# A change to a kernel

A Trainium2 kernel in raw Bass. Each change is traced through the code before it is run; then its result is given, and at the end why.

## The inputs

From the reference program:

~~~python
D_MODEL = 1024
BATCH = 1
SEQ = 512
DEPTH = 2
DEC_BATCH = 1
DEC_SEQ = 32
PAST_LEN = 256
CHUNK = 64
Q_BLOCK = 128
N_HEADS = 8
HEAD_DIM = 64
V_DIM = 2 * HEAD_DIM
ATTN_QK = N_HEADS * HEAD_DIM
ATTN_V = N_HEADS * V_DIM
D_LRU = D_MODEL
LRU_BLOCKS = 16
LRU_BW = D_LRU // LRU_BLOCKS
CONV_W = 4
LRU_C = 8.0
D_FF = 4 * D_MODEL
EPS = 1e-6
NEG = -1e30
IN_SIZES = (ATTN_QK, ATTN_QK, ATTN_QK, ATTN_QK, ATTN_V, D_LRU, D_LRU, D_MODEL, D_MODEL)
D_IN = 4 * ATTN_QK + ATTN_V + 2 * D_LRU + 2 * D_MODEL
kernel_name = "hybrid_diffattn_rglru_streaming_step"
_drawn_inputs = setup_inputs
def setup_inputs(seed: int = 0) -> dict:
    key = jax.random.key(seed)
    ks = jax.random.split(key, 32)
    f32 = jnp.float32
    nrm = lambda k, s, sc: jax.random.normal(k, s, f32) * sc
    gain = lambda k, s: 1.0 + 0.05 * jax.random.normal(k, s, f32)
    u = jax.random.uniform(ks[20], (DEPTH, D_LRU), f32, 0.9, 0.999)
    a_base = u ** (1.0 / LRU_C)
    lru_lambda = jnp.log(a_base) - jnp.log1p(-a_base)
    return {
        'x_prompt': nrm(ks[0], (BATCH, SEQ, D_MODEL), 1.0),
        'x_sample': nrm(ks[1], (DEC_BATCH, DEC_SEQ, D_MODEL), 1.0),
        'cache_k': nrm(ks[2], (DEPTH, DEC_BATCH, PAST_LEN, 2 * N_HEADS, HEAD_DIM), 1.0),
        'cache_v': nrm(ks[3], (DEPTH, DEC_BATCH, PAST_LEN, N_HEADS, V_DIM), 1.0),
        'state_conv': nrm(ks[4], (DEPTH, DEC_BATCH, CONV_W - 1, D_LRU), 1.0),
        'state_lru': nrm(ks[5], (DEPTH, DEC_BATCH, D_LRU), 0.5),
        'w_in': nrm(ks[6], (DEPTH, D_MODEL, D_IN), D_MODEL ** -0.5),
        'lambda_q1': nrm(ks[7], (DEPTH, HEAD_DIM), 0.1),
        'lambda_k1': nrm(ks[8], (DEPTH, HEAD_DIM), 0.1),
        'lambda_q2': nrm(ks[9], (DEPTH, HEAD_DIM), 0.1),
        'lambda_k2': nrm(ks[10], (DEPTH, HEAD_DIM), 0.1),
        'g_sub': gain(ks[11], (DEPTH, V_DIM)),
        'conv_w': nrm(ks[12], (DEPTH, CONV_W, D_LRU), CONV_W ** -0.5),
        'conv_b': nrm(ks[13], (DEPTH, D_LRU), 0.01),
        'w_rg': nrm(ks[14], (DEPTH, LRU_BLOCKS, LRU_BW, LRU_BW), LRU_BW ** -0.5),
        'b_rg': nrm(ks[15], (DEPTH, D_LRU), 0.01),
        'w_ig': nrm(ks[16], (DEPTH, LRU_BLOCKS, LRU_BW, LRU_BW), LRU_BW ** -0.5),
        'b_ig': nrm(ks[17], (DEPTH, D_LRU), 0.01),
        'lru_lambda': lru_lambda,
        'w_branch_attn': nrm(ks[18], (DEPTH, ATTN_V, D_MODEL), ATTN_V ** -0.5),
        'w_branch_lru': nrm(ks[19], (DEPTH, D_LRU, D_MODEL), D_LRU ** -0.5),
        'w_out': nrm(ks[21], (DEPTH, D_MODEL, D_MODEL), D_MODEL ** -0.5),
        'w_up': nrm(ks[22], (DEPTH, D_MODEL, D_FF), D_MODEL ** -0.5),
        'w_down': nrm(ks[23], (DEPTH, D_FF, D_MODEL), D_FF ** -0.5),
        'g_mix_pre': gain(ks[24], (DEPTH, D_MODEL)),
        'g_mix_post': gain(ks[25], (DEPTH, D_MODEL)),
        'g_mlp_pre': gain(ks[26], (DEPTH, D_MODEL)),
        'g_mlp_post': gain(ks[27], (DEPTH, D_MODEL)),
    }
def setup_inputs(seed=0):
    import zlib
    import numpy as np
    out = dict(_drawn_inputs(seed))
    spreads = {}
    factors = {'lambda_q2': 3.328, 'b_rg': 29.665, 'b_ig': 8.0}
    for name, (base, spread) in spreads.items():
        noise = np.random.default_rng([zlib.crc32(name.encode()), seed]).standard_normal(out[name].shape)
        drawn = base * np.exp(spread * noise) if base else spread * noise
        out[name] = __import__('jax').numpy.asarray(drawn.astype(out[name].dtype))
    for name, factor in factors.items():
        out[name] = (out[name] * factor).astype(out[name].dtype)
    return out
~~~

## The kernel

This version passes the check below. Parts that the changes do not touch are left out, as marked.

~~~python
import math
from contextlib import ExitStack
import concourse.bass as bass
from concourse import mybir
P = 128
ALU = mybir.AluOpType
ACT = mybir.ActivationFunctionType
F32 = mybir.dt.float32
F32R = mybir.dt.float32r
EPS = 1e-6
NHEAD = 8
HD = 64
# ... lines 13 to 23 left out
LW = 548
LH = LW // 2
# ... lines 26 to 29 left out
(R_GPRE, R_GPOST, R_MPRE, R_MPOST, R_CW, R_CB, R_BR, R_BI, R_LAM, R_SC, R_SL) = (0, 1, 2, 3, 4, 8, 9, 10, 11, 12, 15)
NEG_DIST = 2.6e32
HW = (288, 256)
HC = (slice(0, 288), slice(288, 544))
# ... lines 34 to 40 left out
def need(eng, sem, value, first=False):
    if first or isinstance(value, int) and value <= 0:
        return
    eng.wait_ge(sem, value)
# ... lines 45 to 55 left out
def hybrid_encoder(nc, A, out):
    DEPTH = A["w_in"].shape[0]
    with ExitStack() as ctx:
# ... lines 59 to 72 left out
            return o
        def sb(name, shape, dt=F32):
            size = 4
            for s in shape[1:]:
                size *= s
            return at(name, shape, dt, room(size))
        def sem(name):
            return ctx.enter_context(nc.semaphore(name))
        TILE = NT * 4
        X = sb("X", [P, KT, NT])
        W_RAW_AT = room(WR * KT * P * 4)
        w_raw = at("w_raw", [P, WR, KT, P], F32, W_RAW_AT)
        w_lo = at("w_lo", [P, WR, KT, P], F32R, W_RAW_AT)
        W_HI_AT = room(2 * KT * P * 4)
        S_AT = room(14592)
        w_hi = at("w_hi", [P, 5, KT, P], F32R, W_HI_AT)
        ident = sb("ident", [P, P])
        ones = sb("ones", [P, P])
        bias_p = sb("bias_p", [P, 2, NP_])
        bias_s = sb("bias_s", [NS, 2, NKS])
        par = sb("par", [P, KT, 32])
        first_gain = sb("first_gain", [P, KT])
        gs = sb("gs", [P, 2])
        neg_lam = sb("neg_lam", [P, 2])
        eps_col = sb("eps_col", [P, 1])
        warm = sb("warm", [P, 1])
        rs_tok = sb("rs_tok", [P, 5])
        mx = sb("mx", [P, 2, 4])
        neg_mx = sb("neg_mx", [P, 2, 4])
        lsum = sb("lsum", [P, 2, 4])
        rl = sb("rl", [P, 2, 4])
# ... lines 104 to 110 stand in the diff
        h_lo = at("h_lo", [P, KT, NT], F32R, H_AT + KT * TILE)
        l_hi = at("l_hi", [P, KT, NT], F32R, H_AT)
        m_hi = at("m_hi", [P, KT, NT], F32R, H_AT + KT * TILE)
        BIG = room(4 * KT * TILE)
        O = at("O", [P, KT, NT], F32, BIG)
        o_lo = at("o_lo", [P, KT, NT], F32R, BIG)
        L = at("L", [P, KT, NT], F32, BIG + KT * TILE)
        l_lo = at("l_lo", [P, KT, NT], F32R, BIG + KT * TILE)
        GA = at("GA", [P, KT, NT], F32, BIG + 2 * KT * TILE)
        m_lo = at("m_lo", [P, KT, NT], F32R, BIG + 2 * KT * TILE)
        qk_hi = at("qk_hi", [P, 4, NT], F32R, BIG + 3 * KT * TILE)
        qk_lo = at("qk_lo", [P, 4, NT], F32R, BIG + 3 * KT * TILE + 4 * TILE)
        GB = at("GB", [P, KT, NT], F32, BIG + 3 * KT * TILE)
        u_hi = at("u_hi", [P, 16, NT], F32R, BIG)
        u_lo = at("u_lo", [P, 16, NT], F32R, BIG + 16 * TILE)
        V_AT = room(5 * 256 * 4 * 2 + 8192)
        v_hi = at("v_hi", [P, 5, 2, VD], F32R, V_AT)
        v_lo = at("v_lo", [P, 5, 2, VD], F32R, V_AT + 5120)
        pk_hi = at("pk_hi", [P, 2, PAST], F32R, V_AT + 10240)
        pk_lo = at("pk_lo", [P, 2, PAST], F32R, V_AT + 12288)
        pv_hi = at("pv_hi", [P, 2, 2 * VD], F32R, V_AT + 14336)
        pv_lo = at("pv_lo", [P, 2, 2 * VD], F32R, V_AT + 16384)
        o_hi = at("o_hi", [P, KT, NT], F32R, V_AT)
        Y = at("Y", [P, KT, NT], F32, V_AT)
        s1 = at("s1", [P, 1792], F32, S_AT)
        s2 = at("s2", [P, 1024], F32, S_AT + 7168)
        pt_lo = at("pt_lo", [P, 1024], F32R, S_AT + 10496)
        stage = at("stage", [P, 2, 5, P], F32, S_AT + 4096)
        sq_o = at("sq_o", [P, NT], F32, S_AT + 9216)
        rr_end = at("rr_end", [P, NT], F32, S_AT + 9216 + TILE)
        R_AT = room(7 * 552 * 4)
        U = at("U", [P, 2, 552], F32, R_AT)
        o_ = R_AT + 2 * 552 * 4
        uc, tr, aa, ti, tm = (at(n, [P, LW], F32, o_ + i * 552 * 4) for i, n in enumerate(["uc", "tr", "aa", "ti", "tm"]))
# ... lines 145 to 159 left out
        gain_row = at("gain_row", [KT, P], F32, BIG + 7 * 4096 + 1024)
        y_out = at("y_out", [P, 5, 2, 512], F32, BIG)
        last_t = at("last_t", [P, P], F32, BIG + 5 * 4096)
        PJ = ctx.enter_context(nc.psum_tensor("PJ", [P, 2, 2, 512], F32))
        PX = ctx.enter_context(nc.psum_tensor("PX", [P, 4, 512], F32))
        w_landed = [sem(f"w_landed{i}") for i in range(WR + 1)]
        w_hi_ready, w_lo_ready, tile_done, evacuated = map(sem, ("w_hi_ready", "w_lo_ready", "tile_done", "evacuated"))
        x_landed = [sem(f"x_landed{g}") for g in range(5)]
        par_landed, lam_landed, gain_landed, gain_turned, gain_ready = map(sem, ("par_landed", "lam_landed", "gain_landed", "gain_turned", "gain_ready"))
        small_landed, x_in_act, x_in_dve = map(sem, ("small_landed", "x_in_act", "x_in_dve"))
        const_step, ident_ready = sem("const_step"), sem("ident_ready")
        lambda_chain, param_chain = sem("lambda_chain"), sem("param_chain")
        x_turned, par_turned, par_step, lam_step, lam_act = map(
            sem, ("x_turned", "par_turned", "par_step", "lam_step", "lam_act"))
        h_hi_ready, h_lo_ready, x_squared, x_summed, x_ssq, x_rs = map(
            sem, ("h_hi_ready", "h_lo_ready", "x_squared", "x_summed", "x_ssq", "x_rs"))
        y_squared, y_summed, y_ssq, y_rs, y_scaled, x_new = map(
            sem, ("y_squared", "y_summed", "y_ssq", "y_rs", "y_scaled", "x_new"))
        half_done, half_evacuated, first_halves_out, xsq_ready = map(
            sem, ("half_done", "half_evacuated", "first_halves_out", "xsq_ready"))
        rs_turned, rs_tok_ready = sem("rs_turned"), sem("rs_tok_ready")
        qk_hi_ready, qk_lo_ready, k_turned, k_staged = map(sem, ("qk_hi_ready", "qk_lo_ready", "k_turned", "k_staged"))
        v_bank_done, v_hi_ready, v_lo_ready = sem("v_bank_done"), sem("v_hi_ready"), sem("v_lo_ready")
        stored = [sem("stored0"), sem("stored1")]
        v_stored = sem("v_stored")
        past_landed, past_turned, pk_hi_ready, pk_lo_ready, pv_hi_ready, pv_lo_ready = map(
            sem, ("past_landed", "past_turned", "pk_hi_ready", "pk_lo_ready", "pv_hi_ready", "pv_lo_ready"))
        bias_ready, scores_done, biased, max_ready, exp_done, norm_step, p_ready = map(
            sem, ("bias_ready", "scores_done", "biased", "max_ready", "exp_done", "norm_step", "p_ready"))
        p_turned, pt_hi_ready, pt_lo_ready, pv_done, o_placed = map(
# ... lines 190 to 197 stand in the diff
        f_gained, half_trio = sem("f_gained"), sem("half_trio")
        out_turned, last_turned, last_placed, out_stored = map(sem, ("out_turned", "last_turned", "last_placed", "out_stored"))
        out_placed, out_placed_dve = sem("out_placed"), sem("out_placed_dve")
        last_stored = sem("last_stored")
        def own_wait(eng):
            eng.nop(nofuse=True)
        def out_bank(grp, half):
            if grp in (1, 2):
                return PX[:, 2, :] if (grp, half) == (1, 0) else PJ[:, 1, 0, :] if (grp, half) == (1, 1) else PX[:, 3 * half, :]
            if grp == 3:
                return PX[:, 1, :] if half == 0 else PJ[:, 1, 1, :]
            return PJ[:, 0, half, :]
        def raw(n):
            return first_raw[:] if n.slot == WR else w_raw[:, n.slot, :, :]
        def low(n):
            return first_lo if n.slot == WR else w_lo[:, n.slot, :, :]
        def mixer_tile(l, first, r, j):
            return TileNo(TL * l + first + 4 * r + j, j, deep=True, apart=2 * l + 1)
        def pair_tile(l, p, i):
            n = TL * l + 12 * p + i
            if p == 0 and i == 0:
                return TileNo(n, WR, WR, 0, apart=2 * l)
            if p == 0 and i < 5:
                return TileNo(n, i % WR, i % WR, 0, apart=2 * l + 1)
            hi = 2 if i == 5 else (i + p + (i > 5)) % 2
            return TileNo(n, i % WR, hi, n - (2 if i in (5, 6, 7) else 1), apart=2 * l + 1)
        def gate_b_tile(l, i):
            if i < 2:
                return TileNo(TL * l + T_GB + i, i, apart=2 * l + 1)
            return TileNo(TL * l + T_GB + i, i % WR, deep=True, apart=2 * l + 1)
# ... lines 228 to 246 left out
        def cols(g):
            return slice(0, P) if g == 0 else slice(NS + P * (g - 1), NS + P * g)
# ... lines 249 to 261 left out
        def turned_block(t, i, kt):
            qs = Q_ORDER[UNITS[t][0]]
            w, n = (NS, 3) if qs == 0 else (P, qs)
            return slice(w * (n * i + kt), w * (n * i + kt) + w)
# ... lines 266 to 296 left out
        def pre_gain(S, k):
            return first_gain[:, k:k + 1] if S == 0 else gain(S // 2, k, R_MPRE if S % 2 else R_GPRE)
        def x_bank(g, b):
            return PX[:, b, :] if g == 4 else PX[:, 2 + b, :] if g == 3 else PJ[:, g - 1, b, :]
        def gain(l, k, row):
            return par[:, k, 16 * l + row:16 * l + row + 1]
        SMALL = [(row, name) for row, name in (
            (R_GPRE, "g_mix_pre"), (R_GPOST, "g_mix_post"), (R_MPRE, "g_mlp_pre"), (R_MPOST, "g_mlp_post"),
            (R_CB, "conv_b"), (R_BR, "b_rg"), (R_BI, "b_ig"), (R_LAM, "lru_lambda"), (R_SL, "state_lru"))]
# ... lines 306 to 317 left out
        def _(sp):
# ... lines 319 to 326 left out
            def load_early(n, source):
                need(sp, tile_done, n.value - 2 * WR + 1)
# ... lines 329 to 331 left out
            def load_layer(l):
# ... lines 333 to 342 left out
                sp.wait_ge(lru_step, 12 * 8 * (l + 1))
# ... lines 344 to 358 left out
            for i in range(WR + 1):
                load_apart(pair_tile(0, 0, i), pair_source(0, 0, i))
                if i == 1:
                    load_x(3)
                    load_x(4)
            for l in range(DEPTH):
                load_layer(l)
                if l < DEPTH - 1:
                    sp.wait_ge(x_ssq, 3 * l + 3)
                    load_apart(pair_tile(l + 1, 0, 0), pair_source(l + 1, 0, 0))
                    load_early(pair_tile(l + 1, 0, WR), pair_source(l + 1, 0, WR))
                    for i in range(1, WR):
                        load(pair_tile(l + 1, 0, i), pair_source(l + 1, 0, i))
            for g in range(5):
                sp.wait_ge(out_placed, 2 * g + 2 if g < 3 else g + 4)
                need(sp, out_placed_dve, g - 2)
                to = out["y_sample"][0] if g == 0 else out["y_prompt"][0, P * (g - 1):P * g, :]
                sp.dma_start(to, y_out[0:NS if g == 0 else P, g, :, :].rearrange("p a b -> p (a b)")).then_inc(out_stored, 16)
            sp.wait_ge(out_stored, 16 * 5)
        @block.gpsimd
        def _(pool):
            pool.memset(ident[:], 0.0).then_inc(const_step, 1)
            pool.wait_ge(const_step, 1)
            pool.affine_select(out=ident[:], in_=ident[:], compare_op=ALU.not_equal, fill=1.0, base=0,
                               pattern=[[-1, P]], channel_multiplier=1).then_inc(ident_ready, 1)
            pool.iota(bias_p[:, 1, :], [[-1, NP_]], base=NP_ - P, channel_multiplier=1,
                      allow_small_or_imprecise_dtypes=True).then_inc(const_step, 1)
            pool.iota(bias_s[:, 1, :], [[-1, NKS]], base=PAST, channel_multiplier=1,
                      allow_small_or_imprecise_dtypes=True).then_inc(const_step, 1)
            for row, name in SMALL[4:]:
                load_small(pool, row, name, small_landed)
# ... lines 390 to 396 stand in the diff
                with nc.allow_non_contiguous_dma(reason="128 values"):
# ... lines 398 to 410 stand in the diff
                need(pool, past_turned, g, first=p == 0)
                need(pool, pv_lo_ready, g, first=p == 0)
                if p > 0:
                    need(pool, lru_step, 24 * (g - 1), first=p == 1)
                elif l > 0:
                    pool.wait_ge(x_new, x_whole(2 * l))
                else:
                    pool.wait_ge(x_in_dve, 5)
                own_wait(pool)
                for m in range(2):
                    pool.dma_start(pk_raw[:, :, m, :], A["cache_k"][l, 0].rearrange("(a t) (m h) d -> m t a (h d)", t=P, m=2)[m][
                        :, :, P * p:P * p + P]).then_inc(past_landed, 16)
                pool.dma_start(pv_raw[:], A["cache_v"][l, 0].rearrange("(a t) h d -> t a (h d)", t=P)[
                    :, :, 256 * p:256 * p + 256]).then_inc(past_landed, 16)
            def past_lo(g):
                pool.wait_ge(pv_hi_ready, g + 1)
                pool.tensor_tensor(pv_lo[:], pv_raw[:], pv_hi[:].bitcast(F32), ALU.subtract).then_inc(pv_lo_ready, 1)
            def store_k(l, p, m):
                g = 4 * l + p
                pool.wait_ge(k_staged, 2 * g + m + 1)
                c = 512 * m + P * p
                own_wait(pool)
                pool.dma_start(out["prompt_k"][l, 0].rearrange("(g t) h d -> t g (h d)", t=P)[:, :, c:c + P],
                               stage[:, m, 1:5, :]).then_inc(stored[m], 16)
                pool.dma_start(out["sample_k"][l, 0].rearrange("t h d -> t (h d)")[:, c:c + P], stage[0:NS, m, 0, :]).then_inc(stored[m], 16)
            def store_v(l, p):
                n = TL * l + 12 * p
                pool.wait_ge(evacuated, n + 5)
                own_wait(pool)
                pool.dma_start(out["prompt_v"][l, 0].rearrange("(g t) h d -> t g (h d)", t=P)[:, :, 256 * p:256 * p + 256],
                               v_rows_at(p)).then_inc(v_stored, 16)
# ... lines 442 to 484 left out
        def _(pe):
# ... lines 486 to 492 left out
            def gemm(n, src, k0, buf, free, first=True, end=True, ks=range(KT), waits=None):
                if ks[0] == 0:
                    tile_in(n)
                    need(pe, evacuated, free)
# ... lines 497 to 571 left out
                        if h == 1 or k >= 4:
                            mm = half_gemm(n2, H, 0, trio_bank(2, h), h, later)
                        if h == 1 and k == KT - 1:
                            mm.then_inc(tile_done, 1)
                        if S == 0 and h == 0 and k in (0, 2):
                            turn_x(3 + k // 2)
                        if S == 0 and h == 0 and k == KT - 1:
                            turn_par()
                        if S == 0 and h == 1 and k == 5:
                            pe.wait_ge(par_step, 1)
                        if h == 0 and k == 1 and S > 0:
                            y_half_sum((S - 1) // 2, (S - 1) % 2, 1)
                        if h == 1 and S % 2 == 0 and k < 4:
                            x_sums(l, 0, (2 * k, 2 * k + 1))
                        if h == 1 and S % 2 == 0 and k >= 5:
                            x_sums(l, 1, (2 * k - 10, 2 * k - 9))
            def fourth(S, n):
                tile_in(n)
                pe.wait_ge(first_halves_out, S + 1)
                half_gemm(n, H, 0, trio_bank(1, 0), 0, range(0, 4))
                if S % 2 == 0:
                    x_sums(S // 2, 1, (6, 7))
                half_gemm(n, H, 0, trio_bank(1, 0), 0, range(4, 8))
                pe.wait_ge(evacuated, n.value - 1)
                half_gemm(n, H, 0, trio_bank(1, 1), 1, range(KT)).then_inc(tile_done, 1)
            def ones_sum(src, bank=0):
                for half in range(2):
                    mm = pe.matmul(PX[:, bank + half, 0:HT], ones[:], src[:, HT * half:HT * half + HT], start=True, stop=True)
                return mm
            def gates(l, p, u):
                g2 = 2 * (4 * l + p) + u
# ... lines 603 to 612 stand in the diff
                pe.wait_ge(lru_act, 5 * g2 + 2)
                ones_sum(sq_o, 2).then_inc(o_ssq, 1)
            def turn_k(l, p, m):
                g = 4 * l + p
                n = TileNo(TL * l, 0) + 12 * p + 2 + m
# ... lines 618 to 624 stand in the diff
                mm.then_inc(k_turned, 1)
            def turn_past(l, p):
                g = 4 * l + p
                pe.wait_ge(past_landed, 48 * (g + 1))
                need(pe, pt_lo_ready, NU * g, first=p == 0)
                for m in range(2):
                    for a in range(2):
                        mm = pe.transpose(PX[:, 2, 256 * m + P * a:256 * m + P * a + P], pk_raw[:, a, m, :], ident[:])
                mm.then_inc(past_turned, 1)
            def v_groups(l, p, grps):
                n, n1 = pair_tile(l, p, 4), pair_tile(l, p, 5)
                assert n.hi == 0 or n.hi == 1
                his = w_hi[:, n.hi:3:2 - n.hi, :, :]
                los = w_lo[:, n.slot:n.slot + 2, :, :]
                for grp in grps:
                    if grp == 1:
                        tile_in(n1)
                        pe.wait_ge(evacuated, n.value - (3 if p == 0 else 1))
                    if grp == 0:
                        pe.wait_ge(evacuated, n.value)
                    at_ = PJ[:, 1, 0, 0:256] if grp == 0 else PJ[:, 0, (grp - 1) // 2, 256 * ((grp - 1) % 2):][:, 0:256]
                    o = at_.rearrange("p (u c) -> p u c", u=2)
                    for k in range(KT):
                        w = (his[:, :, k, :], los[:, :, k, :])
                        for a, b in ((0, 0), (0, 1), (1, 0)):
                            mm = pe.matmul(o, H[a][:, k, cols(grp)], w[b], start=k == 0 and a + b == 0, stop=k == KT - 1 and a == 1)
                    if grp in (2, 4):
                        mm.then_inc(v_bank_done, 1)
                    if grp == 0:
                        mm.then_inc(tile_done, 2)
            def scores(l, p, s):
# ... lines 656 to 661 left out
                need(pe, biased, 2 * sg, first=p + s == 0)
                QK = (qk_hi, qk_lo)
                PK = (pk_hi, pk_lo)
                R = (slice(0, HD), slice(HD, 2 * HD))
# ... lines 666 to 678 left out
            def turn_p(l, p, t):
# ... lines 680 to 683 left out
                need(pe, pt_lo_ready, NU * g + t, first=p + t == 0)
# ... lines 685 to 699 left out
            def weigh_v(l, p, v):
# ... lines 701 to 705 left out
                need(pe, o_placed, NW * g + v, first=p + v == 0)
                V, PV = (v_hi, v_lo), (pv_hi, pv_lo)
                passes = ((0, 0), (0, 1), (1, 0))
                if v < 2:
                    for kt in range(4):
                        c = slice(0, 2 * P) if kt < 3 else slice(P, 2 * P)
# ... lines 712 to 764 left out
            pe.transpose(PX[:, 1, 0:KT], gain_row[:], ident[0:KT, 0:KT]).then_inc(gain_turned, 1)
            turn_x(2)
            for l in range(DEPTH):
                for p in range(4):
                    g = 4 * l + p
                    n, n1, n2, n3 = (pair_tile(l, p, i) for i in range(4))
                    if p == 0:
                        trio(2 * l, (n, n1, n2))
                        fourth(2 * l, n3)
                        pe.wait_ge(x_rs, 6 * l + 4)
                        for grp in range(5):
                            mm = pe.matmul(PX[:, 0, 2 * grp:2 * grp + 2], rs[:, cols(grp)], ident[:, 0:2], start=True, stop=True)
                        mm.then_inc(rs_turned, 1)
                    else:
                        gemm(n, H, 0, 0, n.value - 1)
                        weigh_v(l, p - 1, NW - 1)
                        turn_past(l, p)
                        gemm(n1, H, 0, 1, n.value)
                        pe.wait_ge(pk_lo_ready, g + 1)
                        gates(l, p - 1, 0)
                        gemm(n2, H, 0, 0, n.value + 1)
                        sub_ssq(l, p - 1, 0)
                        gemm(n3, H, 0, 1, n.value + 2, ks=range(0, 4))
                        turn_k(l, p, 0)
                        gemm(n3, H, 0, 1, n.value + 2, ks=range(4, 8))
                    v_groups(l, p, (1,))
                    if p > 0:
                        pe.wait_ge(o_rs, 4 * g - 3)
                        pe.wait_ge(k_staged, 2 * g + 1)
                        gates(l, p - 1, 1)
                    if p == 0:
# ... lines 796 to 806 stand in the diff
                        i = pair_tile(l, p, 6 + j // 2)
                        gemm(i, H, 0, i.slot % 2, i.value - 1, ks=range(4 * (j % 2), 4 * (j % 2) + 4))
                        if j in WEIGH_AT:
                            weigh_v(l, p, WEIGH_AT[j])
                        if j < 10:
                            scores(l, p, j)
                        if j in TURN_AT:
                            turn_p(l, p, TURN_AT[j])
                g = 4 * l + 3
                for i in range(8):
                    n = gate_b_tile(l, i)
                    gemm(n, H, 0, n.slot % 2, n.value - 1)
                    if i == 0:
                        weigh_v(l, 3, NW - 1)
                        pe.wait_ge(o_placed, NW * (g + 1))
                    if i == 1:
                        gates(l, 3, 0)
                    if i == 2:
                        sub_ssq(l, 3, 0)
                    if i == 4:
                        pe.wait_ge(o_rs, 2 * (2 * g) + 1)
                        gates(l, 3, 1)
                    if i == 5:
                        sub_ssq(l, 3, 1)
                for first, src, ready in ((T_WA, (o_hi, o_lo), o_lo_ready), (T_WL, (l_hi, l_lo), l_lo_ready)):
                    with pe.Fori(0, KT // 4) as r:
                        for j in range(4):
                            n = mixer_tile(l, first, r, j)
                            gemm(n, src, 0, j % 2, n.value - 1, waits=(ready, 8 * l + 1) if j == 0 else None)
                M = (m_hi, m_lo)
                for i in range(6):
# ... lines 838 to 865 left out
            pe.wait_ge(lru_step, 12 * 8 * DEPTH)
# ... lines 867 to 880 left out
        def _(act):
            def split_hi(n, first=False):
                act.wait_ge(w_landed[n.slot], n.landed())
                need(act, tile_done, n.held, first=first)
# ... lines 885 to 887 left out
            def h_chunk(S, h, c):
# ... lines 889 to 894 left out
                for k in CHUNKS[c]:
                    act.activation(h_hi[:, k, HC[h]], X[:, k, HC[h]], ACT.Copy, scale=pre_gain(S, k)).then_inc(h_hi_ready, 1)
            def x_chunk_square(h, c):
                kk = slice(CHUNKS[c][0], CHUNKS[c][-1] + 1)
                act.activation(Y[:, kk, HC[h]], X[:, kk, HC[h]], ACT.Square).then_inc(xsq_ready, 1)
            def half_log(dst, ssq, value, done, h):
                act.wait_ge(ssq, value)
                act.activation(dst[:, HC[h]], PX[:, h, 0:HW[h]], ACT.Ln, scale=1.0 / (KT * P), bias=eps_col[:, 0:1]).then_inc(done, 1)
            def half_exp(dst, done, count, h):
                act.wait_ge(done, count)
                act.activation(dst[:, HC[h]], dst[:, HC[h]], ACT.Exp, scale=-0.5).then_inc(done, 1)
# ... lines 906 to 912 left out
            def x_square(l, k):
                if k == 0:
                    need(act, x_ssq, 3 * l, first=l == 0)
# ... lines 916 to 920 left out
            def mix_out(l, i, h=None):
# ... lines 922 to 926 left out
                if t == 0:
                    need(act, y_ssq, 4 * l)
                if t > 2:
                    act.wait_ge(y_summed, sums(l, 0) + t - 2)
                to = acc_y[:] if t == 0 else sq[:, t % 2, :]
                if h is None:
                    act.activation(halves(to), proj(n), ACT.Square, scale=0.5).then_inc(y_squared, 1)
                    act.activation(halves(Y[:, i, :]), proj(n), ACT.Copy, scale=gain(l, i, R_GPOST)).then_inc(evacuated, 1)
                else:
                    o = trio_bank(n.slot % 2, h)
                    act.activation(to[:, HC[h]], o, ACT.Square, scale=0.5).then_inc(y_squared, 1)
                    act.activation(Y[:, i, HC[h]], o, ACT.Copy, scale=gain(l, i, R_GPOST)).then_inc(half_evacuated if h == 0 else evacuated, 1)
            def f_square(l, m, h=None):
                t = m if h is None else m + h
                act.wait_ge(f_scaled, 9 * l + t + 1)
                c = slice(0, NT) if h is None else HC[h]
                if t == 0:
                    need(act, y_ssq, 4 * l + 2)
                if t > 2:
                    act.wait_ge(y_summed, sums(l, 1) + t - 2)
                to = acc_y[:] if t == 0 else sq[:, t % 2, :]
                act.activation(to[:, c], Y[:, m, c], ACT.Square).then_inc(y_squared, 1)
                act.activation(Y[:, m, c], Y[:, m, c], ACT.Copy, scale=gain(l, m, R_MPOST)).then_inc(f_gained, 1)
# ... lines 950 to 982 left out
            def stage_k(l, p, m):
                g = 4 * l + p
                act.wait_ge(k_turned, 2 * g + m + 1)
                need(act, stored[m], 32 * g, first=p == 0)
                if m == 0:
                    need(act, pv_done, NW * g, first=p == 0)
# ... lines 989 to 1001 left out
            def exponents(l, p, s):
# ... lines 1003 to 1005 left out
                for u in range(2):
                    buf = s1_at(qi, u) if m == 0 else s2_at(qi, u)
                    act.activation(buf, buf, ACT.Exp, bias=neg_mx[0:nr, b, 2 * m + u:2 * m + u + 1], scale=SCALE,
                                   accum_out=lsum[0:nr, b, 2 * m + u:2 * m + u + 1]).then_inc(exp_done, 1)
            def p_split(l, p, t):
                g = 4 * l + p
                act.wait_ge(p_turned, NU * g + t + 1)
                if t == 0:
                    act.wait_ge(v_stored, 32 * (g + 1))
                    act.wait_ge(v_lo_ready, 2 * g + 2)
                    need(act, pv_done, NW * g, first=p == 0)
                    need(act, lru_step, 24 * g)
                if t == 4:
                    act.wait_ge(pv_done, NW * g + 2)
                act.activation(pt_part(p, t, 0), turned_part(t), ACT.Copy).then_inc(pt_hi_ready, 1)
            def place_o(l, p, v):
                act.wait_ge(pv_done, NW * (4 * l + p) + v + 1)
                if v < 2:
                    act.activation(O[:, 2 * p + v, cols(3).start:cols(4).stop], PX[:, 3, 0:2 * P], ACT.Copy).then_inc(o_placed, 1)
                else:
                    c = slice(cols(1).start, cols(2).stop) if v == 2 else slice(0, NS)
                    act.activation(O[:, 2 * p:2 * p + 2, c], PX[:, 3, 0:2 * (c.stop - c.start)].rearrange("p (u c) -> p u c", u=2),
                                   ACT.Copy).then_inc(o_placed, 1)
            def next_bias(l, p):
                by = 0.25 if p < 3 else 64.0
                act.wait_ge(biased, 20 * (4 * l + p + 1))
                act.activation(bias_p[:], bias_p[:], ACT.Copy, scale=by).then_inc(bias_ready, 1)
                act.activation(bias_s[:], bias_s[:], ACT.Copy, scale=by).then_inc(bias_ready, 1)
            def gelu(l, p, u):
                act.wait_ge(evacuated, TL * l + 12 * p + 8 + u + 1)
                act.wait_ge(v_stored, 32 * (4 * l + p + 1))
                act.activation(L[:, 2 * p + u, :], T[:, u, :], ACT.Gelu_apprx_tanh).then_inc(gelu_done, 1)
            def gate_a(l, p, u):
                act.wait_ge(evacuated, TL * l + 12 * p + 10 + u + 1)
                act.activation(GA[:, 2 * p + u, :], T[:, u, :], ACT.Tanh, scale=0.5).then_inc(ga_done, 1)
            def conv_start(l, p, u):
                g2 = 2 * (4 * l + p) + u
                f = 2 * p + u
                act.wait_ge(evacuated, TL * l + 12 * p + 6 + u + 1)
                need(act, lru_step, 12 * g2 if u == 0 else 12 * g2 - 9, first=p + u == 0)
                act.activation(uc[:], U[:, u, 0:LW], ACT.Identity, scale=gain(l, f, R_CW), bias=gain(l, f, R_CB)).then_inc(conv_first, 1)
# ... lines 1047 to 1058 stand in the diff
                act.activation(tr[:], tr[:], ACT.Tanh, scale=gain(l, f, R_LAM), bias=gain(l, f, R_LAM)).then_inc(lru_act, 1)
            def lru_root(l, p, u):
                g2 = 2 * (4 * l + p) + u
                act.wait_ge(lru_step, 12 * g2 + 2)
                act.activation(tm[:], tm[:], ACT.Sqrt, scale=-1.0).then_inc(lru_act, 1)
            def sub_square(l, p, u):
                g2 = 2 * (4 * l + p) + u
                act.wait_ge(o_placed, NW * (4 * l + p + 1))
                need(act, o_ssq, g2, first=p + u == 0)
                act.activation(sq_o[:], O[:, 2 * p + u, :], ACT.Square).then_inc(o_squared, 1)
            def sub_log(l, p, u):
                g2 = 2 * (4 * l + p) + u
                act.wait_ge(o_ssq, g2 + 1)
                need(act, o_normed, g2, first=p + u == 0)
                act.activation(halves(rr(p)), PX[:, 2:4, 0:HT], ACT.Ln, scale=1.0 / VD, bias=eps_col[:, 0:1]).then_inc(o_rs, 1)
            def sub_exp(l, p, u):
                g2 = 2 * (4 * l + p) + u
                act.wait_ge(o_rs, 2 * g2 + 1)
                act.activation(rr(p), rr(p), ACT.Exp, scale=-0.5).then_inc(o_rs, 1)
            def up_four(l, c, r):
                first = isinstance(r, int) and c == 0
                for j in range(4):
                    n, i = mlp_tile(l, c, 4 * r, j), 4 * r + j
                    if not first:
                        split_hi(n + 2)
                    elif j == 2:
                        split_hi(mlp_tile(l, 0, 4, 1))
                    act.wait_ge(evacuated, n.value + 1)
                    act.activation(T[:, j % 2, :], T[:, j % 2, :], ACT.Square).then_inc(relu2_done, 1)
                    act.wait_ge(relu2_done, 16 * (2 * l + c) + i + 1)
                    if not isinstance(r, int):
# ... lines 1090 to 1141 left out
            act.activation(lsc[:, 1, :], lsc[:, 0, :], ACT.Exp, scale=-1.0).then_inc(lam_act, 1)
# ... lines 1143 to 1150 left out
            for l in range(DEPTH):
# ... lines 1152 to 1211 left out
                for i in range(8):
# ... lines 1213 to 1226 left out
                    act.activation(GB[:, i, :], T[:, i % 2, :], ACT.Tanh, scale=0.5).then_inc(gb_done, 1)
# ... lines 1228 to 1240 left out
                with act.Fori(0, KT // 4) as r:
                    for j in range(4):
# ... lines 1243 to 1246 left out
                        act.wait_ge(lru_step, 12 * (8 * l + i + 1))
# ... lines 1248 to 1268 left out
                for c in range(2):
# ... lines 1270 to 1272 left out
                    if c == 0:
                        down_four(l, c, 0)
                        act.wait_ge(x_ssq, 3 * l + 3)
                        act.activation(halves(r2q[:]), PX[:, 0:2, 0:HT], ACT.Ln, scale=1.0 / (KT * P), bias=eps_col[:, 0:1]).then_inc(x_rs, 1)
                        act.wait_ge(x_rs, 6 * l + 5)
                        act.activation(r2q[:], r2q[:], ACT.Exp, scale=-1.0).then_inc(x_rs, 1)
# ... lines 1279 to 1298 left out
        def _(dve):
# ... lines 1300 to 1313 left out
            def y_sum(l, s, t, c=slice(0, NT)):
# ... lines 1315 to 1318 left out
            def x_chunk(l, s, h, c):
                Y_ = 2 * l + s
                kk = slice(CHUNKS[c][0], CHUNKS[c][-1] + 1)
# ... lines 1322 to 1399 left out
            def qk_tile(l, p, i):
                g = 4 * l + p
                if i < 2:
                    need(dve, ga_done, 2 * g - 1 + i, first=p == 0)
# ... lines 1404 to 1432 left out
            def u_tile(l, p, u):
                g2 = 2 * (4 * l + p) + u
# ... lines 1435 to 1456 left out
            def bias_max(l, p, s):
# ... lines 1458 to 1461 left out
                if s == 0:
# ... lines 1463 to 1465 left out
                    need(dve, o_ssq, 2 * g, first=p == 0)
                    need(dve, p_turned, NU * g, first=p == 0)
                    need(dve, pv_done, NW * g, first=p == 0)
                if m == 0 and qi > 1:
                    dve.wait_ge(p_turned, NU * g + (1, 2, 4)[qi - 2])
                need(dve, p_ready, 10 * g + 2 * qi - 2 * (1 - m), first=p == 0 and s < 3)
                dve.wait_ge(scores_done, sg + 1)
                own_wait(dve)
                for u in range(2):
                    dve.tensor_tensor_reduce(out=s1_at(qi, u) if m == 0 else s2_at(qi, u), in0=PX[0:nr, u, 0:w],
                                             in1=bias_s[:, u, :] if nr == NS else bias_p[:, u, NP_ - w:NP_],
                                             scale=1.0, scalar=-3.0e38, op0=ALU.add, op1=ALU.max,
# ... lines 1478 to 1502 left out
            def conv(l, p, u):
                g2, f = 2 * (4 * l + p) + u, 2 * p + u
                dve.wait_ge(conv_first, g2 + 1)
                for j in range(1, CW):
                    if j > 1:
                        dve.wait_ge(conv_step, 3 * g2 + j - 1)
                    dve.scalar_tensor_tensor(out=uc[:], in0=U[:, u, j:j + LW], scalar=gain(l, f, R_CW + j), in1=uc[:],
                                             op0=ALU.mult, op1=ALU.add).then_inc(conv_step, 1)
            def lru_a(l, p, u):
                g2 = 2 * (4 * l + p) + u
                need(dve, lru_step, 12 * g2, first=p + u == 0)
                dve.wait_ge(lru_act, 5 * g2 + 3)
                dve.tensor_tensor(tm[:], aa[:], aa[:], ALU.mult).then_inc(lru_step, 1)
                dve.wait_ge(lru_act, 5 * g2 + 4)
                dve.wait_ge(lru_step, 12 * g2 + 1)
                dve.scalar_tensor_tensor(out=tm[:], in0=tm[:], scalar=1.0, in1=tr[:], op0=ALU.add, op1=ALU.mult).then_inc(lru_step, 1)
                dve.scalar_tensor_tensor(out=ti[:], in0=ti[:], scalar=1.0, in1=uc[:], op0=ALU.add, op1=ALU.mult).then_inc(lru_step, 1)
            def lru_b(l, p, u):
                g2, f = 2 * (4 * l + p) + u, 2 * p + u
                dve.wait_ge(lru_act, 5 * g2 + 5)
                dve.wait_ge(lru_step, 12 * g2 + 3)
                dve.scalar_tensor_tensor(out=ti[:], in0=ti[:], scalar=0.5, in1=tm[:], op0=ALU.mult, op1=ALU.mult).then_inc(lru_step, 1)
                dve.wait_ge(lru_step, 12 * g2 + 4)
                dve.tensor_tensor_scan(tm[:, 0:NS], aa[:, 0:NS], ti[:, 0:NS], gain(l, f, R_SL), ALU.mult, ALU.add).then_inc(lru_step, 1)
                dve.tensor_tensor_scan(tm[:, PR:PR + NP_], aa[:, PR:PR + NP_], ti[:, PR:PR + NP_], 0.0, ALU.mult, ALU.add).then_inc(lru_step, 1)
                dve.wait_ge(gelu_done, g2 + 1)
                dve.wait_ge(lru_step, 12 * g2 + 6)
                dve.tensor_tensor(L[:, f, 0:NS], L[:, f, 0:NS], tm[:, 0:NS], ALU.mult).then_inc(lru_step, 1)
                dve.tensor_tensor(L[:, f, NS:NT], L[:, f, NS:NT], tm[:, PR:PR + NP_], ALU.mult).then_inc(lru_step, 1)
                dve.tensor_copy(last[:, l, 0:3, f], U[:, u, 547:550]).then_inc(lru_step, 1)
                dve.tensor_copy(last[:, l, 3:6, f], U[:, u, NS:NS + 3]).then_inc(lru_step, 1)
                dve.tensor_copy(last[:, l, 6:7, f], tm[:, PR + NP_ - 1:PR + NP_]).then_inc(lru_step, 1)
                dve.tensor_copy(last[:, l, 7:8, f], tm[:, NS - 1:NS]).then_inc(lru_step, 1)
            def sub_norm(l, p, u):
                g2 = 2 * (4 * l + p) + u
                f = 2 * p + u
                dve.wait_ge(o_rs, 2 * g2 + 2)
# ... lines 1540 to 1559 left out
            def f_tile(l, m):
                n = mlp_tile(l, 1, 16 + 2 * m - 2 * (m % 2), 2 * (m % 2))
                dve.wait_ge(tile_done, n.value + 2)
                for half in range(2):
                    cl = slice(HT * half, HT * half + HT)
# ... lines 1565 to 1569 left out
            def down_four(l, c, r):
                for j in range(2):
# ... lines 1572 to 1574 left out
                    if c == 0:
                        dve.wait_ge(tile_done, n.value + 2)
                        for half in range(2):
                            cl = slice(HT * half, HT * half + HT)
# ... lines 1579 to 1639 left out
            for l in range(DEPTH):
                dve.tensor_scalar(par[:, :, 16 * l + R_BR:16 * l + R_BR + 2], par[:, :, 16 * l + R_BR:16 * l + R_BR + 2], 0.5, None, ALU.mult)
# ... lines 1642 to 1657 left out
            for l in range(DEPTH):
                for j in range(2):
                    i = dve.tensor_tensor_reduce(out=lprod[:], in0=lq[:, l, 2 * j, :], in1=lq[:, l, 2 * j + 1, :], scale=1.0, scalar=0.0,
# ... lines 1661 to 1852 left out
~~~

## The check

Each version is built for the chip and then run in the instruction-level simulator with its race detector on. The run must end, and the outputs must be finite and agree with the reference within bounds. A version can fail by a data race, a semaphore race, a deadlock, NaN or inf, wrong values, a read of memory that it has not written, or a refusal by the build. The simulator fills memory that was never written with NaN and refuses most reads of bytes that still belong to an earlier tile.

## Change 1, to the kernel above

~~~diff
--- before.py
+++ after.py
@@ -104,7 +104,7 @@
         rl2 = sb("rl2", [P, 2, 2])
         rs = sb("rs", [P, NT])
         last = sb("last", [P, 2, 8, KT])
-        w_gate = sb("w_gate", [P, 2, 2, P])
+        w_gate = sb("w_gate", [P, 2, P])
         T = sb("T", [P, 2, NT])
         H_AT = room(2 * KT * TILE)
         h_hi = at("h_hi", [P, KT, NT], F32R, H_AT)
@@ -190,8 +190,8 @@
             sem, ("p_turned", "pt_hi_ready", "pt_lo_ready", "pv_done", "o_placed"))
         o_squared, o_ssq, o_rs, o_normed, o_hi_ready, o_lo_ready = map(
             sem, ("o_squared", "o_ssq", "o_rs", "o_normed", "o_hi_ready", "o_lo_ready"))
-        wg_zero, wg_landed, hist_ready, conv_first, conv_step, gates_done, lru_act, lru_step = map(
-            sem, ("wg_zero", "wg_landed", "hist_ready", "conv_first", "conv_step", "gates_done", "lru_act", "lru_step"))
+        wg_landed, hist_ready, conv_first, conv_step, gates_done, lru_act, lru_step = map(
+            sem, ("wg_landed", "hist_ready", "conv_first", "conv_step", "gates_done", "lru_act", "lru_step"))
         gelu_done, ga_done, gb_done, l_hi_ready, l_lo_ready, b_scaled, m_hi_ready, m_lo_ready = map(
             sem, ("gelu_done", "ga_done", "gb_done", "l_hi_ready", "l_lo_ready", "b_scaled", "m_hi_ready", "m_lo_ready"))
         relu2_done, u_hi_ready, u_lo_ready, f_scaled = map(sem, ("relu2_done", "u_hi_ready", "u_lo_ready", "f_scaled"))
@@ -390,7 +390,6 @@
             for l in range(DEPTH):
                 pool.dma_start(rows[16 * l + R_CW:16 * l + R_CW + 4, :], A["conv_w"][l]).then_inc(small_landed, 16)
                 pool.dma_start(rows[16 * l + R_SC:16 * l + R_SC + 3, :], A["state_conv"][l, 0]).then_inc(small_landed, 16)
-            pool.memset(w_gate[:], 0.0).then_inc(wg_zero, 1)
             for l in range(DEPTH):
                 for j, name in enumerate(("lambda_q1", "lambda_k1", "lambda_q2", "lambda_k2")):
                     pool.dma_start(lq[:, l, j, :], A[name][l].partition_broadcast(P)).then_inc(lam_landed, 16)
@@ -398,13 +397,12 @@
                     pool.dma_start(gs[:, l:l + 1], A["g_sub"][l].rearrange("(p o) -> p o", o=1)).then_inc(lam_landed, 16)
             def load_gate_weights(l, p):
                 g = 4 * l + p
-                need(pool, wg_zero, 1)
-                need(pool, gates_done, 2 * g, first=p == 0)
+                need(pool, gates_done, 4 * g, first=p == 0)
                 own_wait(pool)
                 for u in range(2):
                     for j, name in enumerate(("w_rg", "w_ig")):
                         for b in range(2):
-                            pool.dma_start(w_gate[64 * b:64 * b + 64, u, j, 64 * b:64 * b + 64],
+                            pool.dma_start(w_gate[64 * b:64 * b + 64, u, 64 * (j ^ b):64 * (j ^ b) + 64],
                                            A[name][l, 4 * p + 2 * u + b]).then_inc(wg_landed, 16)
             def load_past(l, p):
                 g = 4 * l + p
@@ -603,10 +601,12 @@
                 pe.wait_ge(wg_landed, 16 * 8 * (4 * l + p + 1))
                 pe.wait_ge(conv_step, 3 * g2 + 3)
                 need(pe, lru_act, 5 * g2, first=p + u == 0)
-                for j in range(2):
-                    for half in range(2):
-                        mm = pe.matmul(PX[:, 2 * j + half, 0:LH], w_gate[:, u, j, :], uc[:, LH * half:LH * half + LH], start=True, stop=True)
-                mm.then_inc(gates_done, 1)
+                for half in range(2):
+                    for b in range(2):
+                        rows_ = slice(64 * b, 64 * b + 64)
+                        mm = pe.matmul(PX[:, 2 * b + half, 0:LH], w_gate[rows_, u, :], uc[rows_, LH * half:LH * half + LH], start=True, stop=True)
+                        if half == 1:
+                            mm.then_inc(gates_done, 1)
             def sub_ssq(l, p, u):
                 g2 = 2 * (4 * l + p) + u
                 pe.wait_ge(o_squared, g2 + 1)
@@ -618,7 +618,7 @@
                 pe.wait_ge(evacuated, n.value + 1)
                 need(pe, k_staged, 2 * g + m, first=p + m == 0)
                 if p > 0:
-                    pe.wait_ge(lru_act, 10 * g - 9 + 5 * m)
+                    pe.wait_ge(lru_act, 10 * g - 8 + 5 * m)
                 for grp in range(5):
                     o = PX[:, 1, 0:P] if grp == 0 else PX[:, 0, P * (grp - 1):P * grp]
                     mm = pe.transpose(o, T[:, m % 2, cols(grp)], ident[:])
@@ -796,11 +796,13 @@
                         pe.wait_ge(rs_tok_ready, l + 1)
                         turn_k(l, p, 0)
                     v_groups(l, p, (2,))
-                    turn_k(l, p, 1)
+                    if p == 0:
+                        turn_k(l, p, 1)
                     v_groups(l, p, (3,))
                     if p == 0:
                         turn_past(l, p)
                     else:
+                        turn_k(l, p, 1)
                         sub_ssq(l, p - 1, 1)
                     v_groups(l, p, (4, 0))
                     for j in range(12):
@@ -1047,12 +1049,15 @@
             def gate_acts(l, p, u):
                 g2 = 2 * (4 * l + p) + u
                 f = 2 * p + u
-                act.wait_ge(gates_done, g2 + 1)
+                act.wait_ge(gates_done, 2 * g2 + 2)
                 need(act, lru_step, 12 * g2, first=p + u == 0)
                 need(act, pv_lo_ready, 4 * l + p + 2 if p < 3 else 0)
                 for j, t in enumerate((tr, ti)):
-                    act.activation(t[:].rearrange("p (a b) -> p a b", a=2), PX[:, 2 * j:2 * j + 2, 0:LH], ACT.Tanh, scale=0.5,
-                                   bias=gain(l, f, R_BR + j)).then_inc(lru_act, 1)
+                    for b in range(2):
+                        to, of = slice(64 * b, 64 * b + 64), slice(64 * (j ^ b), 64 * (j ^ b) + 64)
+                        i = act.activation(t[to, :].rearrange("p (a b) -> p a b", a=2), PX[of, 2 * b:2 * b + 2, 0:LH], ACT.Tanh, scale=0.5,
+                                           bias=gain(l, f, R_BR + j)[to, :])
+                    i.then_inc(lru_act, 1)
                 act.wait_ge(lru_act, 5 * g2 + 1)
                 act.activation(aa[:], tr[:], ACT.Exp, scale=gain(l, f, R_LAM), bias=gain(l, f, R_LAM)).then_inc(lru_act, 1)
                 act.wait_ge(lru_act, 5 * g2 + 3)
~~~

### Trace

1. The hunks in order.
 - `w_gate` goes from [P,2,2,P] to [P,2,P], 2048 to 1024 bytes per partition.
 - Semaphore `wg_zero` goes, and so does its memset.
 - `load_gate_weights`: the wait becomes `gates_done` 4g. The eight DMAs target columns `64*(j^b)`.
 - `gates`: matmuls of K=64 into PX bank `2*b+half`, with two increments of `gates_done` per call.
 - `turn_k`: the `lru_act` wait goes from 10g-9+5m to 10g-8+5m.
 - For p>0, `turn_k(l, p, 1)` moves behind `v_groups(l, p, (3,))`.
 - `gate_acts`: waits for `gates_done` 2*g2+2. Four Tanh instructions run on 64 partitions, with `lru_act` raised on each second one.

2. Space and names. Allocations after `w_gate` move down by 1024 bytes, a multiple of 32, so growth is negative. Every printed use of `wg_zero` is removed: the creation, the memset and the `need`. No NameError arises on printed lines.

3. Is all of `w_gate` written now that the memset is gone? For each u, b=0 (rows 0-63) receives j=0 at columns 0-63 and j=1 at 64-127. b=1 (rows 64-127) receives j=0 at `64*(0^1)`=64-127 and j=1 at 0-63. All 128 columns of both row halves are covered. There are 2*2*2 = 8 DMAs, so `wg_landed` rises by 128 per pair, and the wait `16 * 8 * (4 * l + p + 1)` still means all landed. The matmul reads no unwritten byte.

4. Values. For b=0, `w_gate[0:64, u, :]` against `uc[0:64]` gives w_rg block 0 on output partitions 0-63 and w_ig block 0 on 64-127, in banks 0 and 1. For b=1 the output has w_ig block 1 on 0-63 and w_rg block 1 on 64-127, in banks 2 and 3. The Tanh reads:
 - j=0,b=0: of 0-63, banks 0-1, to tr[0:64]: rg block 0.
 - j=0,b=1: of 64-127, banks 2-3, to tr[64:128]: rg block 1.
 - j=1,b=0: of 64-127, banks 0-1, to ti[0:64]: ig block 0.
 - j=1,b=1: of 0-63, banks 2-3, to ti[64:128]: ig block 1.
 The bias is cut with `[to, :]`, which is the output channel. Column order: two halves of LH=274 fill 548 = LW, as the rearrange into a=2 expects. The dropped blocks were multiplications by zero, so the sums agree.

5. Are the operands legal? The stationary operand is 64 rows by 128 columns and the moving one 64 by 274, both starting at partition 0 or 64. The output starts at partition 0 and 274 fp32 fit in one bank. Both operands are F32. The ACT instruction has input, output and bias at possibly different starts: for j=1,b=0 input 64, output 0, bias 0. All have 64 partitions and starts in {0, 64}. The different-quadrant hang that the Trainium skill describes in "VectorE: DVE Perf Modes" concerns Vector instructions with two SBUF inputs. Here the engine is Scalar with one tensor input in PSUM. Whether the builder minds the bias start differing from the input start is not shown by any line.

6. Two row tiles at once. The Trainium skill, in "PSUM — Partial Sum Buffer", says that writes from different row tiles of one tiling mode into one bank × quadrant collide. The order is half 0: b=0 bank 0, b=1 bank 2; half 1: b=0 bank 1, b=1 bank 3. Each bank has exactly one row tile as writer within a call. Against the previous call, `need(pe, lru_act, 5*g2)` demands, except at p + u == 0 where `first` skips it, that the previous call's consumers have finished. No pair in one bank overlaps.

7. Counts of `gates_done`. Each call adds 2: one from b=0 and one from b=1, both in half 1. Call g2 ends at 2*g2+2, which `gate_acts` waits for, so both row tiles are done. First call: 2. g2=7: 16. Last, g2=15: 32. Pool before pair g: 2g calls made, 4g increments. g=1: 4; g=7: 28. Each threshold needs every increment made so far, so the order of the two tiles cannot matter. The `first=p == 0` skip at l=1 was there before. What precedes it on the pool queue is left out; a chain through ACT now covers both final increments. No other printed line waits on `gates_done`.

8. Do both Tanhs of one j stand behind one increment? The b=0 instruction carries none; the b=1 one carries it. The Trainium skill calls the ScalarE queue strict FIFO ("TensorE: Matmul & The Clock Gate"), so the earlier half has finished when the later one signals. `lru_act` still totals 5 per unit: two Tanhs, Exp, the second Tanh into tr, Sqrt. The thresholds 5*g2+1 to 5*g2+5 keep their meaning.

9. Who reuses banks 0 and 1? Formerly j=0 alone read them; now j=1 reads them too, on partitions 64-127. Would `turn_k` overwrite the ig block 0 values? For m=0 the wait is 10g-8 = 5*(2g-2)+2, both Tanhs of unit (p-1,0). For m=1 it is 10g-3 = 5*(2g-1)+2, both of unit (p-1,1). For g=1: 2 and 7. For g=7: 62 and 67. The new wait covers exactly the added reader.

10. Who reuses banks 2 and 3? `sub_ssq` waits for `lru_act` 5*g2+2, after all four reads. `gates(l, p-1, 1)` comes behind `o_rs` 4g-3 (the log that reads banks 2-3 for unit 2g-2) and `k_staged` 2g+1 (banks 0-1). `gates(l, p-1, 0)` comes behind `pk_lo_ready` after `turn_past`. In the tail, `sub_ssq(l, 3, 0)` stands between `gates(l, 3, 0)` and `gates(l, 3, 1)`, and `sub_ssq(l, 3, 1)` follows the latter. The scores into banks 0-1 of pair p follow `turn_k(l, p, 1)` on PE. The bank set written by `gates` did not grow.

11. The moved `turn_k(l, p, 1)`. Group 3 writes `PJ[:, 0, 1, 0:256]`. Its cover is the wait in group 1, `evacuated` n.value-1 = TL*l+12p+3, i.e. tiles 0-2, of which tile 2 used PJ[:,0]. Group 3 has no wait of its own and no increment (only 2 and 4 do), so it does not need `turn_k`. The bank evacuated after group 2 is `PJ[:, 0, 0]`, a different one. Does `T[:, 1, :]` survive the extra time? `turn_k` still precedes groups 4 and 0 and tiles 6 to 11 on PE, so the next projection bound for T cannot be finished earlier. Nothing overwrites it.

12. A new cycle? The m=1 wait rises by one, to the second Tanh pair of the same `gate_acts` call whose first one was needed before. Between the two j passes ACT has no wait, and `gates(l, p-1, 1)` is issued on PE earlier. `sub_ssq(l, p-1, 1)` still follows `turn_k(l, p, 1)`. No new edge closes a loop.

13. Forecast. The riskiest new access is the PSUM read of banks 0-1 by the j=1 Tanh while PE goes on to `turn_k`; `pe.wait_ge(lru_act, 10 * g - 8 + 5 * m)` closes it. What remains is builder handling of the shifted ACT operands and any unprinted user of `gates_done`. A pass is expected.

Verdict before the run: it passes the check (chance of passing: 85 in 100).

### Result

The version passed the check. It also gave the right result on a Trainium2 chip.

## Why change 1 passed

A near version failed with a data race:

~~~text
PsumBankConflict: PSUM bank conflict (core 0): PE WRITE(PX) and the earlier Activation READ(PX) both use PSUM bank 5, partitions 64-95, and nothing orders them: the earlier instruction is Activation instruction #135 and engine PE is only synchronized with Activation instructions through #134.
Prior Instruction I-15753 : ACT Activation out=[dt.float32@ti_106_set:[[548, 64], [1, 548]]] in=[dt.float32@PX_set+131072:[[2048, 64], [512, 2], [1, 274]], dt.float32@par_57_set+42:[[256, 64], [1, 1]], 0.5, 0] func=ActivationFunctionType.Tanh 
[cut]
~~~

From that version to this one:

~~~diff
--- before.py
+++ after.py
@@ -619,5 +619,5 @@
                 need(pe, k_staged, 2 * g + m, first=p + m == 0)
                 if p > 0:
-                    pe.wait_ge(lru_act, 10 * g - 9 + 5 * m)
+                    pe.wait_ge(lru_act, 10 * g - 8 + 5 * m)
                 for grp in range(5):
                     o = PX[:, 1, 0:P] if grp == 0 else PX[:, 0, P * (grp - 1):P * grp]
@@ -797,9 +797,11 @@
                         turn_k(l, p, 0)
                     v_groups(l, p, (2,))
-                    turn_k(l, p, 1)
+                    if p == 0:
+                        turn_k(l, p, 1)
                     v_groups(l, p, (3,))
                     if p == 0:
                         turn_past(l, p)
                     else:
+                        turn_k(l, p, 1)
                         sub_ssq(l, p - 1, 1)
                     v_groups(l, p, (4, 0))
~~~

The change makes the `ti` Tanh read banks it did not read before. The old code gave `tr` PX banks 0-1 and `ti` banks 2-3, so `10 * g - 9 + 5 * m`, which counts only the first Tanh of a unit, freed banks 0-1 for `turn_k`. Now `PX[of, 2 * b:2 * b + 2, 0:LH]` takes half of `ti` from banks 0-1, partitions 64-127. `pe.wait_ge(lru_act, 10 * g - 8 + 5 * m)` waits for the second increment too.

The near version kept the old wait. Its message fits exactly. Input offset 131072 with row 2048 is partition 64, PX bank 0 onward. `par` offset 42 is 32 + `R_BI` (10), so f=1, l=0, unit g2=1. The writer is likely `turn_k(0, 1, 1)`, whose first transpose writes `PX[:, 1, 0:P]`, bank 5 if PX follows PJ's four banks. Its wait was 6 = 5*1+1, the `tr` pair, #134 by the message; #135 starts `ti`. The new wait is 7.

For m=0, `sub_ssq(l, p-1, 0)` already waits for `5 * g2 + 2` earlier on PE, so m=1 was the open case. The rule, engines ordered per bank and quadrant, comes from the message and from "PSUM — Partial Sum Buffer". Moving `turn_k` later orders nothing by itself; that the new wait alone passes is not run.

The trace in hindsight. The forecast was right, and step 9 decided it: it found the added reader of banks 0-1 and recounted 2 and 7 for g=1, 62 and 67 for g=7. It did not note that `sub_ssq(l, p-1, 0)` already covers m=0.

Step 11 is false in "(only 2 and 4 do)": group 0 also increments, with `mm.then_inc(tile_done, 2)`. Group 3 still has none, so the conclusion stands.

Step 7 leaned on left-out pool lines, step 10 on the unprinted raise of `pk_lo_ready`, and step 12 on ACT's unprinted call order. The pass settles the doubt of step 5 about shifted ACT operands and bias, in the build and on the chip, and shows that no unprinted use of `gates_done` broke the run.

To carry over. When a change re-packs matmul results so that a later instruction also reads a PSUM bank, recount every wait that frees that bank for its next writer. It must reach an increment that covers the last reader (such as its own or that of a later compute instruction on its engine), not only the reader that used to be the only one, unless an earlier wait already covers the last reader.
